# A change to a kernel

A Trainium2 kernel in Tile. Each change is traced through the code before it is run; then its result is given, and at the end why.

## The inputs

From the reference program:

~~~python
D_MODEL = 1024
BATCH = 1
SEQ = 2048
DEPTH = 1
CHUNK = 64
MEM_LEN = 256
FOX_HEADS = 8
FOX_HEAD_DIM = 64
FOX_WIDTH = FOX_HEADS * FOX_HEAD_DIM
POOL_WIDTH = D_MODEL - FOX_WIDTH
POOL_WINDOWS = (2, 4, 8, 16)
POOL_GROUPS = len(POOL_WINDOWS)
POOL_GROUP_DIM = POOL_WIDTH // POOL_GROUPS
IN_COLS = 3 * FOX_WIDTH + POOL_WIDTH + FOX_HEADS
MEM_HEADS = 4
MEM_HEAD_DIM = 128
MEM_WIDTH = MEM_HEADS * MEM_HEAD_DIM
D_FF = ((-(-8 * D_MODEL // 3) + 255) // 256) * 256
Q_BLOCK = 128
EPS = 1e-6
kernel_name = "fox_pool_hybrid_encoder"
_drawn_inputs = setup_inputs
def setup_inputs(seed: int = 0) -> dict:
    key = jax.random.key(seed)
    ks = jax.random.split(key, 24)
    f32 = jnp.float32
    D = D_MODEL
    def nrm(k, shape, fan_in):
        return jax.random.normal(k, shape, f32) * (fan_in ** -0.5)
    def gain(k, shape):
        return 1.0 + 0.05 * jax.random.normal(k, shape, f32)
    return {
        "x": jax.random.normal(ks[0], (BATCH, SEQ, D), f32),
        "mem": jax.random.normal(ks[1], (BATCH, MEM_LEN, D), f32),
        "g_mix": gain(ks[2], (DEPTH, D)),
        "w_in": nrm(ks[3], (DEPTH, D, IN_COLS), D),
        "b_forget": 3.0 + 0.5 * jax.random.normal(ks[4], (DEPTH, FOX_HEADS), f32),
        "g_q_fox": gain(ks[5], (DEPTH, FOX_HEAD_DIM)),
        "g_k_fox": gain(ks[6], (DEPTH, FOX_HEAD_DIM)),
        "w_pool": nrm(ks[7], (DEPTH, POOL_GROUPS, POOL_GROUP_DIM, POOL_GROUP_DIM), POOL_GROUP_DIM),
        "pool_scale": gain(ks[8], (DEPTH, POOL_WIDTH)),
        "w_out": nrm(ks[9], (DEPTH, D, D), D),
        "g_mem_q": gain(ks[10], (DEPTH, D)),
        "g_mem_kv": gain(ks[11], (DEPTH, D)),
        "w_mem_q": nrm(ks[12], (DEPTH, D, MEM_WIDTH), D),
        "w_mem_kv": nrm(ks[13], (DEPTH, D, 2 * MEM_WIDTH), D),
        "g_q_mem": gain(ks[14], (DEPTH, MEM_HEAD_DIM)),
        "g_k_mem": gain(ks[15], (DEPTH, MEM_HEAD_DIM)),
        "w_mem_out": nrm(ks[16], (DEPTH, MEM_WIDTH, D), MEM_WIDTH),
        "g_ffn": gain(ks[17], (DEPTH, D)),
        "w_gate_up": nrm(ks[18], (DEPTH, D, 2 * D_FF), D),
        "w_down": nrm(ks[19], (DEPTH, D_FF, D), D_FF),
    }
def setup_inputs(seed=0):
    import zlib
    import numpy as np
    out = dict(_drawn_inputs(seed))
    spreads = {}
    factors = {'g_q_fox': 6.075,
     'g_k_fox': 5.966,
     'g_mem_q': 8.0,
     'g_mem_kv': 8.0,
     'g_q_mem': 8.0,
     'g_k_mem': 8.0,
     'g_ffn': 8.0}
    for name, (base, spread) in spreads.items():
        noise = np.random.default_rng([zlib.crc32(name.encode()), seed]).standard_normal(out[name].shape)
        drawn = base * np.exp(spread * noise) if base else spread * noise
        out[name] = __import__('jax').numpy.asarray(drawn.astype(out[name].dtype))
    for name, factor in factors.items():
        out[name] = (out[name] * factor).astype(out[name].dtype)
    return out
~~~

## The kernel

This version passes the check below. Parts that the changes do not touch are left out, as marked.

~~~python
from contextlib import ExitStack
import concourse.bass as bass
import concourse.tile as tile
from concourse import mybir
from concourse.masks import make_identity
from concourse._compat import with_exitstack
F32 = mybir.dt.float32
F32R = mybir.dt.float32r
AF = mybir.ActivationFunctionType
ALU = mybir.AluOpType
AX = mybir.AxisListType
PSUM = bass.MemoryType.PSUM
DRAM = bass.MemoryType.DRAM
P = 128
S = 2048
D = 1024
KD = D // P
NT = S // P
# ... lines 19 to 21 left out
POOLW = D - FOXW
NG = 4
MEM = 256
MH = 4
# ... lines 26 to 34 left out
def block_kernel(ctx: ExitStack, tc: tile.TileContext, x, xT, memT, cols, rows, w_qkvf, w_p, w_pool, w_out,
                 w_mem_q, w_mem_kv, w_mem_out, w_gu, w_down, g_ffn_row, out):
    nc = tc.nc
    EN = mybir.EngineType
    in_order = lambda *more: tc.manual_schedule(engines={EN.PE, *more})
    act, dve, pool, pe, sp = nc.scalar, nc.vector, nc.gpsimd, nc.tensor, nc.sync
    def opened(stack, name, bufs=1, **kw):
        return stack.enter_context(tc.tile_pool(name=name, bufs=bufs, reuse_waits="tile", **kw))
    def f(ap):
        return ap.bitcast(F32)
    def turned(out, src):
        return pe.transpose(out.bitcast(F32R), src, identr[:])
# ... lines 47 to 49 left out
    def sub_hi(lo, src, hi, eng=None):
        (eng or dve).tensor_tensor(out=lo, in0=src, in1=f(hi), op=ALU.subtract)
    def mm3(ps, st, mv, first, last, goes_on=False):
        (sh, sl), (mh, ml) = st, mv
        pe.matmul(ps, lhsT=sh, rhs=mh, start=first, stop=False, skip_group_check=goes_on)
        pe.matmul(ps, lhsT=sh, rhs=ml, start=False, stop=False, skip_group_check=goes_on)
        pe.matmul(ps, lhsT=sl, rhs=mh, start=False, stop=last, skip_group_check=goes_on)
    def rsqrt(outp, ms, inv_n=None):
        if inv_n is not None:
# ... lines 59 to 66 left out
    sp.dma_start(colt[:], cols)
# ... lines 68 to 71 left out
    pinv = rowt[:, 136:200].rearrange("p (g t) -> p g t", g=NG)
# ... lines 73 to 76 left out
    gffn = cst.tile([P, KD], F32, name="gffn")
# ... lines 78 to 93 left out
    h1d = [dr.tile([P, D], F32, name=f"h1d{n}") for n in range(NT)]
    h2d = [dr.tile([P, D], F32, name=f"h2d{n}") for n in range(NT)]
    wod = [dr.tile([P, D], F32, name=f"wod{n}") for n in range(NG)]
    wqd = [dr.tile([2 * P, MW], F32, name=f"wqd{n}") for n in range(KD // 2)]
# ... lines 98 to 108 left out
    class Slots:
# ... lines 110 to 112 left out
        def take(self, dt):
            n = self.free.pop(0)
# ... lines 115 to 117 left out
    def x_load(b, src=xTk, qs=range(4)):
        while len(xlow) > 4:
            xsl.free.append(xlow.pop(0))
        tiles = []
        for q in qs:
            n, raw = xsl.take(F32)
            sp.dma_start(raw[:], src[:, 2 * q:2 * q + 2, b * B:(b + 1) * B])
            tiles.append((n, raw))
        return tiles
    def x_split(tiles, part=None, qs=range(4), join=True):
        for q in qs:
            n, raw = tiles[q]
            hi = xp.tile([P, 2, B], F32R, tag="xhi", name="xhi", bufs=8)
            act.copy(hi[:], raw[:])
            if part is not None:
# ... lines 133 to 139 left out
            sub_hi(lo[:], raw[:], hi[:])
# ... lines 141 to 145 left out
    def x_parts(tiles):
        return tuple(zip(*(x_part(tiles, k) for k in range(KD))))
    def split_gain(hi, lo, raw, gain):
        act.activation(hi, raw, AF.Copy, scale=gain)
        dve.scalar_tensor_tensor(out=lo, in0=raw, scalar=gain, in1=f(hi), op0=ALU.mult, op1=ALU.subtract)
    def split(hi, lo, raw, gain=None, eng=None):
        if gain is None:
            act.copy(hi, raw)
            sub_hi(lo, raw, hi, eng)
        else:
            split_gain(hi, lo, raw, gain)
    whi = [None] * KD
    wlo = [None] * KD
    wph = [None] * KD
    wpl = [None] * KD
    HIS = 16
    with ExitStack() as c0:
        was = ExitStack()
# ... lines 164 to 178 left out
        first = in_order(EN.DVE, EN.Activation, EN.Pool, EN.SP)
        first.__enter__()
        kv = [[kvp.tile([P, MW], F32, name=f"kv{m}{a}") for a in range(2)] for m in range(2)]
        wk = [None] * KD
        wsl = Slots(wa, [P, WP], "wl", KD)
        w_raw = [None] * KD
        def w_in_hi(k, dt):
            return wa.tile([P, WP], dt, tag=f"wh{k}", name=f"wh{k}", bufs=1)
        def load_kv(k):
            wk[k] = w_in_hi(k, F32)[:, :2 * MW]
            sp.dma_start(wk[k], w_mem_kv[k * P:(k + 1) * P, :])
# ... lines 190 to 196 left out
        def load_w_in(k):
            n, raw = wsl.take(F32) if k < KD - 1 else (None, slab(3))
            w_raw[k] = n, raw[:, :QKVF]
            sp.dma_start(w_raw[k][1], w_qkvf[k * P:(k + 1) * P, :])
# ... lines 201 to 218 left out
        for k in range(KD):
# ... lines 220 to 230 left out
            for m in range(2):
                ms_ = slice(m * P, (m + 1) * P)
                for a in range(2):
                    as_ = slice(a * MW, (a + 1) * MW)
                    mm3(kv[m][a][:], (mh[:, ms_], ml[:, ms_]), (wh[:, as_], wl[:, as_]), k == 0, k == KD - 1)
            if k < 4:
                load_kv(k + 4)
            if k == 1:
                sp.dma_start(rowt[:], rows.partition_broadcast(P))
                load_w_in(0)
            if k == 3:
                for c in range(1, KD):
# ... lines 243 to 251 left out
        sp.dma_start(gffn[:], g_ffn_row.rearrange("(k p) -> p k", p=P))
# ... lines 253 to 256 left out
        mks, msk = ([zp.tile([P, MH, P], F32, tag="st", name="mks", bufs=4) for _ in range(2)] for _ in range(2))
# ... lines 258 to 260 left out
        for n in range(2, 4):
            sp.dma_start(mkvd[n], f(mkv[n]))
# ... lines 263 to 272 left out
        def mem_keys():
            for m in range(2):
                tp = tpp.tile([P, MH, P], F32, tag="tp", name="tp", bufs=3)
                for h in range(MH):
                    pe.transpose(tp[:, h], mks[m][:, h], ident[:])
                ms_ = slice(m * P, (m + 1) * P)
                split_gain(mkh[:, :, ms_], mkl[:, :, ms_], tp[:], gk_mem)
            for n in range(2):
                sp.dma_start(mkvd[n], f(mkv[n]))
        with ExitStack() as c1:
            zpp = opened(xstack, "zpp", space=PSUM)
            def project(i, j, hs, ls, ns, k_outer=False):
                zps = {n: zpp.tile([P, ZC[n + 1] - ZC[n]], F32, tag="z", name="zps", bufs=4) for n in ns}
                ts = slice(j * P, (j + 1) * P)
                for k, n in ([(k, n) for k in range(KD) for n in ns] if k_outer else [(k, n) for n in ns for k in range(KD)]):
                    sl = slice(ZC[n], ZC[n + 1])
                    mm3(zps[n][:], (hs[k][:, ts], ls[k][:, ts]), (whi[k][:, sl], wlo[k][:, sl]), k == 0, k == KD - 1)
# ... lines 290 to 296 left out
            for k in range(2, KD):
# ... lines 298 to 301 left out
            def normed_heads(i, z):
# ... lines 303 to 305 left out
                act.copy(vr[:, :, 0, :], zv)
                sub_hi(vr[:, :, 1, :], zv, vr[:, :, 0, :])
                sp.dma_start(vd[:, :, i, :].rearrange("h p c -> p h c"), vq[:, :1024].rearrange("p (h c) -> p h c", h=H))
# ... lines 309 to 324 left out
            def head_parts(z, qn, rq):
                qf = qn.rearrange("p (h d) -> p h d", d=DH)
                zr = slab(2, dt=F32R)[:].rearrange("p (h a d) -> p h a d", h=2 * H, a=2)
                act.copy(zr[:, :, 0, :], qf)
                sub_hi(zr[:, :, 1, :], qf, zr[:, :, 0, :])
# ... lines 330 to 333 left out
            def to_heads(i, zr, qs):
                for q in qs:
                    st = zp.tile([P, 4, P], F32, tag="st", name="st", bufs=4)
                    tp = tpp.tile([P, 4, P], F32, tag="tp", name="tp", bufs=3)
                    for e in range(4):
                        pe.transpose(tp[:, e, :].bitcast(F32R),
                                     zr[:, 4 * q + e].rearrange("p a d -> p (a d)"), identr[:])
                    act.copy(st[:], tp[:])
                    sp.dma_start(qkT[q][:, :, i * P:(i + 1) * P].rearrange("h p t -> p h t"), st[:])
            wp = opened(lstack, "wp")
            def project_p(hs, ls, zs, ks, gs=range(NG)):
                per = NG // len(zs)
                for k, g in ([(k, g) for k in ks for g in gs] if per == 1 else
                             [(k, g) for g in gs for k in ks]):
                    mm3(zs[g // per][:, g % per], (wph[k][:, g * P:(g + 1) * P], wpl[k][:, g * P:(g + 1) * P]),
                        (hs[k], ls[k]), k == 0, k == KD - 1)
# ... lines 350 to 352 left out
            def load_w_p(k):
# ... lines 354 to 359 left out
                sp.dma_start(w_raw[k], w_p[k * P:(k + 1) * P, :])
# ... lines 361 to 372 left out
            def stat_rows(rbp):
                rb = xp.tile([P, 2, B], F32, tag="xsq", name="rbs", bufs=2)[:, 0]
                act.copy(rb, rbp[:])
                return rb
            def columns(b, zs, rb, prev):
                pT = pt.tile([P, NG, HIS + B], F32, tag="pT", name="pT", bufs=2)
                if prev is None:
# ... lines 380 to 382 left out
                per = NG // len(zs)
# ... lines 384 to 387 left out
            def cumulated():
# ... lines 389 to 416 left out
                sp.dma_start(cd[:], mn[:])
# ... lines 418 to 421 left out
            for b in range(NB):
                hs, ls = x_parts(xt)
                for j in range(2):
# ... lines 425 to 430 left out
                    elif b == NB - 1:
                        for k in range(NPRE, KD):
# ... lines 433 to 448 left out
                    if 2 <= i < 6:
                        sp.dma_start(wod[i - 2][:], w_out[(i - 2) * P:(i - 1) * P, :])
                    elif 6 <= i < 10:
                        sp.dma_start(wqd[i - 6][:], w_mem_q[2 * (i - 6) * P:2 * (i - 5) * P, :])
# ... lines 453 to 466 left out
            zs = [zpp.tile([P, 2, B], F32, tag="z", name="zp", bufs=4) for _ in range(NG)]
# ... lines 468 to 474 left out
            for k in range(NPRE, KD):
# ... lines 476 to 480 left out
            raw_pool = zp.tile([P, NG, P], F32, tag="st", name="wr", bufs=4)
            sp.dma_start(raw_pool[:], w_pool.rearrange("g c d -> c g d"))
            x_split(xt, qs=range(2))
            wop_raw = []
            for g in range(NG):
                wop_raw.append(pt.tile([P, D], F32, tag="xr", name="wr", bufs=4))
                sp.dma_start(wop_raw[g][:], w_out[FOXW + g * P:FOXW + (g + 1) * P, :])
            project_p(*nxt, zs, range(NPRE, KD))
# ... lines 489 to 491 left out
            first.__exit__(None, None, None)
    cdr = cd[:].rearrange("(h i) t -> h (i t)", h=H)
    def load_values(h):
        v = hp.tile([P, NT, P], F32R, tag="v", name="v", bufs=2)
        sp.dma_start(f(v[:]), vd[h])
        return v
    def load_head(h, pl, queue=sp):
# ... lines 499 to 506 left out
    with xstack:
# ... lines 508 to 512 left out
        wpT = [wp2.tile([P, NG, P], F32R, name=f"wpT{c}") for c in "hl"]
        def turn_w_pool():
            tp = tpp.tile([P, NG, P], F32, tag="tp", name="tp", bufs=3)
            for g in range(NG):
                pe.transpose(tp[:, g], raw_pool[:, g], ident[:])
            for g in range(NG):
                split_gain(wpT[0][:, g], wpT[1][:, g], tp[:, g], pscale[:, g:g + 1])
        def fold_w_pool():
            for a in range(2):
                for g in range(NG):
# ... lines 523 to 526 left out
        def windows(b, pT):
            cur = pT
            mixed = pt.tile([P, NG, B], F32, tag="mixed", name="mixed")
            for st in range(NG):
                sh = 1 << st
                lead = 2 * sh - 1
                nx = pt.tile([P, NG, HIS + B], F32, tag=f"s{st % 2}", name=f"s{st}")
# ... lines 534 to 544 left out
        def mixed_parts(mixed):
            mxh = pt.tile([P, NG, B], F32R, tag="mxh", name="mxh", bufs=2)
            mxl = pt.tile([P, NG, B], F32R, tag="mxl", name="mxl", bufs=2)
            act.copy(mxh[:], mixed[:])
            sub_hi(mxl[:], mixed[:], mxh[:])
            return mxh, mxl
        def out_pool(b, mxh, mxl):
            for j in range(2):
                i = 2 * b + j
                ts = slice(j * P, (j + 1) * P)
                if b < NB - 1:
                    xr = pt.tile([P, D], F32, tag="xr", name="xr", bufs=4)[:]
                    sp.dma_start(xr, x[i * P:(i + 1) * P, :])
                else:
                    xr = x_last[:, j]
                for a in range(2):
                    ps = tpp.tile([P, 512], F32, tag="tp", name="oo", bufs=3)
                    for g in range(NG):
                        mm3(ps[:], (mxh[:, g, ts], mxl[:, g, ts]), (wop[g, a][0][:], wop[g, a][1][:]),
                            g == 0, g == NG - 1)
                    as_ = slice(a * 512, (a + 1) * 512)
                    dve.tensor_tensor(out=xr[:, as_], in0=ps[:], in1=xr[:, as_], op=ALU.add)
                (pool if b < NB - 1 else sp).dma_start(h1d[i][:], xr)
        with in_order():
            mixed, mxs, wop = {}, {}, {}
            for n in range(NB + 2):
                if 0 < n < NB:
                    hs, ls = nxt
                    zs = [zpp.tile([P, 2, B], F32, tag="z", name="zp", bufs=4) for _ in range(2)]
                    project_p(hs, ls, zs, range(KD), range(2))
                    if n == 1:
                        to_heads(NT - 1, zr, range(4))
                        turn_w_pool()
                    if n + 1 < NB:
                        rbp = stat_bcast(diag)
                    project_p(hs, ls, zs, range(KD), range(2, 4))
                    if n + 1 < NB:
                        xt = x_load(n + 1)
                        x_split(xt)
                    pT = columns(n, zs, rb, pT)
                    if n + 1 < NB:
                        rb = stat_rows(rbp)
                    if n <= 3:
                        next(cum)
                if n + 1 < NB:
                    nxt = x_parts(xt)
                if n == 5:
                    head0 = load_head(0, hpa)
                if n == NB:
                    lstack.close()
                    hp = opened(hps, "hp")
                    x_last = hp.tile([P, 2, D], F32, tag="v", name="xr", bufs=2)
                    sp.dma_start(x_last[:], x[(NT - 2) * P:, :].rearrange("(j p) c -> p j c", p=P))
                    v0 = load_values(0)
                if n == 2:
                    fold_w_pool()
                if n - 2 >= 0:
                    out_pool(n - 2, *mxs.pop(n - 2))
                if 0 <= n - 1 < NB:
                    mxs[n - 1] = mixed_parts(mixed.pop(n - 1))
                if n == 0:
                    rb = stat_rows(stat_bcast(stat_diag(1)))
                if n + 2 < NB:
                    diag = stat_diag(n + 2)
                if n < NB:
                    mixed[n] = windows(n, pT)
                if n == 1:
                    for a in range(2):
                        for g in range(NG):
                            wop[g, a] = split_part(wq_, wop_raw[g][:, a * 512:(a + 1) * 512], f"wop{g}{a}")
    LEAD, LAG = 22, 3
    EX, X2, INV = 7, 2, 2
    BACK, SCALE, ADDED = 22, 12, 8
    SHARE, RECIP = 8, 4
    rest, last_parts = [], []
    hpb = opened(hps, "hpb")
    wof, wq, cats = {}, {}, {}
    def load_cat(i):
        c = (wdp.tile([P, NT, P], F32R, tag="wd", name="v", bufs=1) if i == 1 else
             hp.tile([P, NT, P], F32R, tag="v", name="v", bufs=2))
        cats[i] = c[:, :NG], c[:, NG:2 * NG], f(c[:, 2 * NG:3 * NG])
        sp.dma_start(cats[i][2], catT[i // 4][:, i % 4 * P:(i % 4 + 1) * P].rearrange("(k p) t -> p k t", p=P))
    def split_cat(i):
        hi, lo, raw = cats[i]
        dve.tensor_copy(hi, raw)
        sub_hi(lo, raw, hi)
    with ExitStack() as c0:
        spool = opened(c0, "spool")
        tpool = opened(c0, "tpool")
        sps = opened(c0, "sps", space=PSUM)
        tps = opened(c0, "tps", space=PSUM)
        aps = opened(c0, "aps", space=PSUM)
        due = []
        def later(n, fn):
            due.append([n, fn])
        def tick():
            for e_ in due:
                e_[0] -= 1
            for e_ in [e_ for e_ in due if e_[0] <= 0]:
                due.remove(e_)
                e_[1]()
        def row_tile(b, g, dt):
            n, w_ = f"s{b}g{g}", min(1024, 512 * (b + 1) - 1024 * g)
            t_ = spool.tile([P, 4 * w_ + 2], dt, tag=n, name=n, bufs=1)
            if dt == F32R:
                dve.memset(f(t_[:, 4 * w_:]), 0.0)
            return t_[:, :4 * w_].rearrange("p (q c) -> p q c", q=4)
        def score_items(unit):
            h, b = unit["u"]
            qs, kh, kl, cb, v = unit["head"]
            unit["l"] = l = tpool.tile([P, 4, 2], F32, tag="l", name="l", bufs=4)
            pool.memset(l[:], 0.0)
            unit["exps"] = [[], []]
            tiles = [row_tile(b, g, F32) for g in range(b // 2 + 1)]
            for q in range(4):
                i = 4 * b + q
                n = (i + 1) * P
                s = [t_[:, q] for t_ in tiles]
                cm = hp.tile([P, 512], F32, tag="cm", name="cm", bufs=3)
                w_ = (q + 1) * P
                pool.affine_select(out=cm[:, :w_], in_=cb[:, 512 * b:512 * b + w_], pattern=[[-1, w_]],
                                   compare_op=ALU.is_ge, fill=BIG, base=q * P, channel_multiplier=1)
                mx = tpool.tile([P, 5], F32, tag="mx", name="mx", bufs=8)
                for c in range(b + 1):
                    w = min(512, n - 512 * c)
                    wn = max(256, w)
                    cs = slice(512 * c, 512 * c + w)
                    ps = sps.tile([P, 512], F32, tag="s", name="sps", bufs=3)
                    for a, kk in enumerate((kh, kl)):
                        pe.matmul(ps[:, :wn], lhsT=qs[:, i * P:(i + 1) * P], rhs=kk[:, 512 * c:512 * c + wn],
                                  start=(a == 0), stop=(a == 1))
                    dve.tensor_tensor_reduce(out=s[c // 2][:, 512 * (c % 2):512 * (c % 2) + w], in0=ps[:, :w], in1=(cm[:, :w] if c == b else cb[:, cs]),
                                             scale=1.0, scalar=BIG, op0=ALU.add, op1=ALU.min, accum_out=mx[:, c:c + 1])
                    if c == b:
                        ng = mx[:, 4:5] if b else mx[:, 0:1]
                        if b:
                            later(3, lambda mx=mx, ng=ng: dve.tensor_reduce(out=ng, in_=mx[:, :b + 1], axis=AX.X,
                                                                             op=ALU.min))
                        def expo(s=s, l=l, q=q, ng=ng, n=n, g=0):
                            v_ = s[g][:, :min(1024, n - 1024 * g)]
                            unit["exps"][g].append(act.activation(v_, v_, AF.Exp, bias=ng, scale=-1.0,
                                                                  accum_out=l[:, q, g:g + 1]))
                        later(EX, expo)
                        if n > 1024:
                            later(EX + X2, lambda expo=expo: expo(g=1))
                    yield True
            later(EX + X2 + INV, lambda: inverse(unit))
        def inverse(unit):
            h, b = unit["u"]
            l = unit["l"]
            li = tpool.tile([P, 4], F32, tag="li", name="li", bufs=8)
            pool.tensor_tensor(out=li[:], in0=l[:, :, 0], in1=l[:, :, 1], op=ALU.add)
            def turned_over():
                dve.reciprocal(li[:], li[:])
                sp.dma_start(ld[4 * h + b], li[:])
                later(BACK - RECIP, lambda: inverse_back(unit))
            later(RECIP, turned_over)
        def inverse_back(unit):
            h, b = unit["u"]
            unit["lb"] = lbs = tpool.tile([P, 512], F32, tag="lbs", name="lbs", bufs=3)
            sp.dma_start(lbs[:], ld[4 * h + b].rearrange("t q -> (t q)").partition_broadcast(P))
        def finish(unit, acc):
            h, b = unit["u"]
            fo = tpool.tile([P, 512], F32, tag="fo", name="fo", bufs=3)
            if h < H - 1:
                act.copy(fo[:], acc[:])
            else:
                act.copy(fo[:DH], acc[DH:])
                dve.tensor_tensor(out=fo[:DH], in0=acc[:DH], in1=fo[:DH], op=ALU.add)
            later(SCALE, lambda: scale(unit, fo))
        def scale(unit, fo):
# ... lines 716 to 720 left out
            (sp if h < H - 1 else pool).dma_start(cat, fo[:DH])
# ... lines 722 to 724 left out
        def value_items(unit):
# ... lines 726 to 736 left out
            def step(flush=False):
                for e_ in list(wait):
                    e_[0] -= 1
                    if e_[0] < 0 or flush:
                        wait.remove(e_)
                        weighted(*e_[1])
            for j in range(nk):
# ... lines 744 to 749 left out
                tp = tps.tile([P, 512], F32, tag="tp", name="tp", bufs=3)
                for q in range(q0, 4):
                    t_ = turned(tp[:, q * P:(q + 1) * P], rows[:, q, j % 8 * P:(j % 8 + 1) * P])
# ... lines 753 to 762 left out
                if nchunk[0] % SHARE == 0 and 0 < j < nk - 4 and not (h == H - 1 and b >= 2):
                    lag += 2
                    pf = tpool.tile([P, 512], F32, tag="pf", name="pf", bufs=2)
                    act.copy(pf[:], tp[:])
                    pool.tensor_tensor(out=ph[:], in0=pf[:], in1=ones[:, 0:1].to_broadcast([P, 512]), op=ALU.mult)
                    sub_hi(pl[:], pf[:], ph[:], pool)
                else:
                    act.copy(ph[:, sl], tp[:, sl])
                    sub_hi(pl[:, sl], tp[:, sl], ph[:, sl])
# ... lines 772 to 784 left out
        def load_w_of():
            for n, (hi, lo) in enumerate(halves(hpa)):
                g, a = n // 2, n % 2
                wof[g, a] = hi, lo
                sp.dma_start(f(lo), wod[g][:, a * 512:(a + 1) * 512])
                later(10 + 4 * n, lambda hi=hi, lo=lo: split(hi, lo, f(lo), eng=pool))
        def load_w_q():
            for n, (hi, lo) in enumerate(halves(hpb)):
                wq[n] = hi, lo
                sp.dma_start(f(lo), wqd[n // 2][n % 2 * P:(n % 2 + 1) * P, :])
# ... lines 795 to 816 left out
        with in_order(EN.DVE, EN.Activation):
            sg, vg = all_scores(), all_values()
            lead, more = 0, True
            while True:
                if more and lead < LEAD:
                    n = next(sg, None)
                    more = n is not None
                    lead += more
                else:
                    n = next(vg, None)
                    if n is None:
# ... lines 828 to 838 left out
    def turn(bank, src, n, hi, lo, gain=None, after=None):
        for q in range(0, n, 4):
            tp = bank()
            for e_ in range(4):
                if after is None:
                    pe.transpose(tp[:, e_], src[:, q + e_], ident[:])
                else:
                    needs(turned(tp[:, e_], src[:, q + e_]), after)
            if gain is None:
                act.copy(hi(q), tp[:])
                sub_hi(lo(q), tp[:], hi(q))
            else:
                act.activation(hi(q), tp[:], AF.Copy, scale=gain)
                dve.scalar_tensor_tensor(out=lo(q), in0=tp[:], scalar=gain, in1=f(hi(q)), op0=ALU.mult,
                                         op1=ALU.subtract)
    FT = 512
    hTd = [dr.tile([KD, P, FT], F32, name=f"hTd{n}") for n in range(S // FT)]
# ... lines 856 to 865 left out
        hi, lo = (slab(2 * (n % 2) + c, (hpa, hpb)[n // 2], F32R) for c in range(2))
        ops[op] = [(hi[:, j * FT:(j + 1) * FT], lo[:, j * FT:(j + 1) * FT]) for j in range(4)]
    def token_ops(ps_, j, raw, names, eng=dve):
        x11, x12, x21, x22 = raw
        for n, x_ in enumerate(raw):
            sp.dma_start(x_, hTd[2 * ps_ + n // 2][j + 4 * (n % 2)])
        tt = lambda o, p_, q_, op, e_=dve: e_.tensor_tensor(out=o, in0=p_, in1=q_, op=op)
# ... lines 873 to 882 left out
        yield
        tt(x11, x22, x11, ALU.subtract)
        put("s2", x11)
        put("s1", x22)
        put("s3", x21)
        tt(x12, x12, x11, ALU.subtract, eng)
        put("s4", x12)
        yield
    LATE = 4
    def turn_normed(i, q, hn, tp, st, after=None):
        for e_ in range(4):
            src = hn[:, e_ * P:(e_ + 1) * P]
            if after is None:
                pe.transpose(tp[:, e_], src, ident[:])
            else:
                needs(turned(tp[:, e_], src), after)
        dve.tensor_tensor(out=st[:], in0=tp[:], in1=gffn[:, q:q + 4].unsqueeze(2).to_broadcast([P, 4, P]), op=ALU.mult)
        pool.dma_start(hTd[i // 4][q:q + 4, :, i % 4 * P:(i % 4 + 1) * P].rearrange("k p t -> p k t"), st[:])
    def raw_in_v(j):
        v = hp.tile([P, 4, FT], F32, tag="v", name="xraw", bufs=2)
        return [v[:, n] for n in range(4)]
    places = []
    def word_pair():
        if not places:
            places.extend(range(8))
        t_ = pair_place(places.pop(0))
        return t_[:, 0], t_[:, 1]
    def weights_raw(t, pl, tag):
        raw = pl.tile([P, KD, 2, P], F32, tag=tag, name="graw", bufs=2 if tag == "v" else 1)
        sp.dma_start(raw[:], w_gu[t].rearrange("p (k a c) -> p k a c", k=KD, a=2))
        return raw
    def weight_ops(raw):
        b = {(kh, a): raw[:, 4 * kh:4 * kh + 4, a] for kh in range(2) for a in range(2)}
        quad = lambda v: v.rearrange("p (k c) -> p k c", k=4)
        sum_ = lambda n: quad(hp.tile([P, FT], F32, tag="cm", name=n, bufs=3)[:])
        w = {}
        def put(nm, v):
            w[nm] = hi, lo = word_pair()
            split(quad(hi), quad(lo), v)
        sub = lambda o, p_, q_: dve.tensor_tensor(out=o, in0=p_, in1=q_, op=ALU.subtract)
        put("b11", b[0, 0])
        put("b21", b[1, 0])
        t1 = sum_("t1")
        sub(t1, b[0, 1], b[0, 0])
        t2 = sum_("t2")
        sub(t2, b[1, 1], t1)
        put("t2", t2)
        put("t1", t1)
        sub(b[0, 1], b[1, 1], b[0, 1])
        put("t3", b[0, 1])
        sub(b[1, 0], b[1, 0], t2)
        put("t4", b[1, 0])
        put("b22", b[1, 1])
        return w
    wwp = opened(hps, "wwp")
    wdp = opened(hps, "wdp")
    last_pair = []
    def pair_place(n):
        return (last_pair[0] if n == 7 else wwp).tile([P, 2, 512], F32R, tag=f"ww{n}", name=f"ww{n}", bufs=1)
    with ExitStack() as c0:
        ptp = opened(c0, "ptp")
        h1p = opened(c0, "h1p")
        w4 = opened(c0, "w4")
        tk = opened(c0, "tk")
        bigp = opened(c0, "bigp", space=PSUM)
        def h1t(i):
            h1 = h1p.tile([P, D], F32, tag="h1", name="h1", bufs=6)
            sp.dma_start(h1[:], h1d[i][:])
            return h1
        h1s = {}
        def load_tile(i):
            h1s[i] = h1t(i)
            for c in (i, i + 1):
                if c < NT and c not in cats:
                    load_cat(c)
                    split_cat(c)
        def out_fox(i, a):
            h1, (hi, lo, _) = h1s[i], cats[i]
            ps = bigp.tile([P, 512], F32, tag="mm", name="mmps", bufs=2)
            for g in range(NG):
# ... lines 963 to 974 stand in the diff
                junk = ptp.tile([P, D + 16], F32, tag="pm1", name="junk", bufs=1)[:, :D]
            else:
                junk = hTl.rearrange("p k t -> p (k t)")
            ms = tk.tile([P, 1], F32, tag="hms", name="hms", bufs=2)
            act.activation(junk, h1[:], AF.Square, scale=1.0 / 32.0, accum_out=ms[:])
# ... lines 980 to 986 stand in the diff
            for k in range(KD):
                mm3(ps[:], (hTh[:, k], hTl[:, k]), wq[k], k == 0, k == KD - 1)
            mqt = ptp.tile([P, MW + 16], F32, tag="mq", name="mq", bufs=1)
            mq = mqt[:, :MW].rearrange("p (h d) -> p h d", h=MH)
            act.activation(mqt[:, :MW], ps[:], AF.Copy, scale=r[:])
            sq = hp.tile([P, MH, P], F32, tag="cm", name="mqsq", bufs=3)
            act.activation(sq[:], mq, AF.Square)
            ms4 = tk.tile([P, MH], F32, tag="ms4", name="ms4", bufs=2)
            dve.tensor_reduce(out=ms4[:], in_=sq[:], axis=AX.X, op=ALU.add)
            r4 = tk.tile([P, MH], F32, tag="r4", name="r4", bufs=2)
            rsqrt(r4[:], ms4[:], 1.0 / P)
            done = pool.tensor_tensor(out=mq, in0=mq, in1=r4[:].unsqueeze(2).to_broadcast([P, MH, P]), op=ALU.mult)
            return viewed(ptp, "mq", MW, pool).rearrange("p (h d) -> p h d", h=MH), done
        def query_t(mq, done):
            mqt = pair_place(4)[:].rearrange("p a (h t) -> p a h t", h=MH)
            mqh, mql = mqt[:, 0], mqt[:, 1]
            transposed(mq, MH, lambda q: mqh, lambda q: mql, gqm[:], after=done)
            return mqh, mql
        def softmax(i, mqh, mql, late):
            sc = bigp.tile([P, MH, MEM], F32, tag="sc", name="scps", bufs=1)
            for h in range(MH):
                mm3(sc[:, h], (mqh[:, h], mql[:, h]), (mkh[:, h], mkl[:, h]), True, True)
            ng = tk.tile([P, MH], F32, tag="ng4", name="ng4", bufs=2)
            dve.tensor_reduce(out=ng[:], in_=sc[:], axis=AX.X, op=ALU.max, negate=True)
            pmt = ptp.tile([P, D + 16], F32, tag=f"pm{i % 2}", name="pm", bufs=1)
            pm = pmt[:, :D].rearrange("p (h m) -> p h m", h=MH)
            l4 = tk.tile([P, MH], F32, tag="l4", name="l4", bufs=2)
            for h in range(MH):
                act.activation(pm[:, h], sc[:, h], AF.Exp, bias=ng[:, h:h + 1], scale=1.0, accum_out=l4[:, h:h + 1])
            dve.reciprocal(l4[:], l4[:])
            eng = dve if late else pool
            done = eng.tensor_tensor(out=pm, in0=pm, in1=l4[:].unsqueeze(2).to_broadcast([P, MH, MEM]), op=ALU.mult)
            return viewed(ptp, f"pm{i % 2}", D, eng), done
        def weights_tm(pm, done, pTh, pTl, j):
            ts = slice(j * P, (j + 1) * P)
            transposed(pm.rearrange("p (n t) -> p n t", n=2 * MH), 2 * MH,
                       lambda q: pTh[:].rearrange("p h m t -> p (h m) t")[:, q:q + 4, ts],
                       lambda q: pTl[:].rearrange("p h m t -> p (h m) t")[:, q:q + 4, ts], tag="mo" if j else "tp",
                       after=done)
        def mem_values(pTh, pTl):
            moh, mol = (pair_place(n)[:].rearrange("p a (h t) -> p (a h) t", t=B) for n in (5, 6))
            for h2 in range(2):
                mo = bigp.tile([P, 2, B], F32, tag="mo", name="mops", bufs=2)
                for e_ in range(2):
                    h = 2 * h2 + e_
                    hs_ = slice(h * P, (h + 1) * P)
                    for m in range(2):
                        mm3(mo[:, e_], (mvh[:, m, hs_], mvl[:, m, hs_]), (pTh[:, h, m], pTl[:, h, m]), m == 0, m == 1)
                act.copy(moh[:, 2 * h2:2 * h2 + 2], mo[:])
                sub_hi(mol[:, 2 * h2:2 * h2 + 2], mo[:], moh[:, 2 * h2:2 * h2 + 2])
            return moh, mol
        def mem_out(i, h1, mo, a):
            ts = slice((i % 2) * P, (i % 2 + 1) * P)
            as_ = slice(a * 512, (a + 1) * 512)
            ps = bigp.tile([P, 512], F32, tag="mm", name="mmps", bufs=2)
            for k in range(MH):
                mm3(ps[:], (mo[0][:, k, ts], mo[1][:, k, ts]), (wm[k, a][0][:], wm[k, a][1][:]),
                    k == 0, k == MH - 1)
            dve.tensor_tensor(out=h1[:, as_], in0=ps[:], in1=h1[:, as_], op=ALU.add)
            if a == 1:
                pool.dma_start(h2d[i][:], h1[:])
                if i >= NT - LATE:
                    return
                last = i == NT - 5
                hn = (h1p.tile([P, D], F32, tag="h1", name="hn", bufs=6) if last else
                      ptp.tile([P, D + 16], F32, tag=f"pm{i % 2}", name="hn", bufs=1))[:, :D]
                ms = tk.tile([P, 1], F32, tag="fms", name="fms", bufs=2)
                act.activation(hn, h1[:], AF.Square, scale=1.0 / 32.0, accum_out=ms[:])
                r = tk.tile([P, 1], F32, tag="fr", name="fr", bufs=2)
                rsqrt(r[:], ms[:])
                done = act.activation(hn, h1[:], AF.Copy, scale=r[:])
                hns[i] = (hn, None) if last else (viewed(ptp, f"pm{i % 2}", D, pool), done)
        hns = {}
        def ffn_turn(i):
            hn, after = hns.pop(i)
            own = h1p.tile([P, KD, P], F32, tag="h1", name="hst", bufs=6) if i == NT - 5 else None
            for q in range(0, KD, 4):
                turn_normed(i, q, hn[:, q * P:(q + 4) * P], bigp.tile([P, 4, P], F32, tag="tp", name="tp2", bufs=2),
                            own[:, q:q + 4] if own is not None else hp.tile([P, 4, P], F32, tag="cm", name="hst", bufs=3),
                            after)
        def token_steps():
            for j in range(4):
                yield from token_ops(0, j, raw_in_v(j), SLABS)
        todo = token_steps()
        tokens = lambda n: [next(todo, None) for _ in range(n)]
        with in_order(EN.SP):
            qd, mqd, qtd, pmd, pts, mod = {}, {}, {}, {}, {}, {}
            load_cat(1)
            split_cat(1)
            for n in range(2):
                load_tile(n)
                for a in range(2):
                    out_fox(n, a)
            qd[0] = query(h1s[0], True)
            for job in last_parts:
                job()
            mkv = [pair_place(n)[:].rearrange("p a c -> p (a c)") for n in range(4)]
            mkh, mkl = (t_.rearrange("p (h m) -> p h m", h=MH) for t_ in mkv[:2])
            mvh, mvl = (t_.rearrange("p (m c) -> p m c", m=2) for t_ in mkv[2:])
            wm = {}
            for n in range(NT + 1):
                if n < NT:
                    mqd[n] = query_norm(*qd.pop(n))
                if n - 5 in hns and n < NT:
                    ffn_turn(n - 5)
                ahead = n < 4
                i = n + 2 if ahead else n + 1
                if i < NT and i not in h1s:
                    load_tile(i)
                    if not ahead:
                        for a in range(2):
                            out_fox(i, a)
                if n < 2:
                    for e_ in range(2 * n, 2 * n + 2):
                        sp.dma_start(f(mkv[e_]), mkvd[e_])
                elif n < 4:
                    for h in range(2 * n - 4, 2 * n - 2):
                        for a in range(2):
                            wm[h, a] = hi, lo = [w4.tile([P, 512], F32R, name=f"wm{h}{a}{c}") for c in "hl"]
                            raw = hp.tile([P, 512], F32, tag="cm", name="wmr", bufs=3)
                            sp.dma_start(raw[:], w_mem_out[h * P:(h + 1) * P, a * 512:(a + 1) * 512])
                            split(hi[:], lo[:], raw[:])
                i = n - 3
                if i % 2 == 1 and 0 <= i < NT:
                    mod[i // 2] = mem_values(*pts.pop(i // 2))
                if n == NT - 1:
                    for op in SLABS:
                        slab_op(op)
                if n == NT:
                    head_raw = weights_raw(0, wdp, "wd")
                if n >= NT - 1:
                    tokens(1)
                i = n - 1
                if 0 <= i < NT:
                    pmd[i] = softmax(i, *qtd.pop(i), i >= NT - 3)
                i = n - 2
                if 0 <= i < NT:
                    if i % 2 == 0:
                        pts[i // 2] = [ptp.tile([P, MH, 2, B], F32R, tag=t, name=t, bufs=1) for t in ("pTh", "pTl")]
                    weights_tm(*pmd.pop(i), *pts[i // 2], i % 2)
                if n >= NT - 1:
                    tokens(1)
                i = n - 4
                if ahead:
                    out_fox(n + 2, 0)
# ... lines 1132 to 1138 stand in the diff
                    mem_out(i, h1s.pop(i), mod[i // 2], 1)
                if n < NT:
                    qtd[n] = query_t(*mqd.pop(n))
                if n >= NT - 1:
                    tokens(1)
            out_mem = lambda i, a: mem_out(i, h1s[i], mod[i // 2], a)
            out_mem(NT - 3, 0)
            tokens(1)
            weights_tm(*pmd.pop(NT - 1), *pts[NT // 2 - 1], 1)
            out_mem(NT - 3, 1)
            mod[NT // 2 - 1] = mem_values(*pts.pop(NT // 2 - 1))
            ffn_turn(NT - 5)
            tokens(1)
            places.extend((0, 1, 2, 3, 4, 5, 6, 7))
            head = weight_ops(head_raw)
            for i in range(NT - 2, NT):
                for a in range(2):
                    out_mem(i, a)
    with hps, ExitStack() as c0:
        fb = opened(c0, "ffb")
        fps = opened(c0, "fps", space=PSUM)
        last_pair.append(fb)
        temp = lambda n: fb.tile([P, FT], F32, tag="t", name=n, bufs=14)[:]
        bank = lambda n: fps.tile([P, FT], F32, tag=f"bk{n}", name=f"bk{n}", bufs=1)[:]
        OPS = ("x11", "x12", "s2", "s1", "s3", "s4", "x22")
        def late_ops():
            for op in ("s4", "s3", "x22"):
                ops[op] = [tuple(fb.tile([P, FT], F32R, tag=f"{op}{c}{j}", name=f"{op}{c}{j}", bufs=1)[:]
                                 for c in "hl") for j in range(4)]
        def load_late(op):
            late_raw[op] = [temp("xr") for _ in range(4)]
            for j in range(4):
                sp.dma_start(late_raw[op][j], hTd[1][j + 4] if op == "x22" else late_d[op][j][:])
        def put_late(op):
            for j in range(4):
                split(*ops[op][j], late_raw[op][j])
        late_raw = {}
        def late_tile(i):
            halves = [temp("h2") for _ in range(2)]
            ms = fb.tile([P, 2], F32, tag="fms", name="fms", bufs=2)
            for a, hv in enumerate(halves):
                sp.dma_start(hv, h2d[i][:, a * FT:(a + 1) * FT])
                act.activation(bank(6 + a), hv, AF.Square, scale=1.0 / 32.0, accum_out=ms[:, a:a + 1])
            pool.tensor_tensor(out=ms[:, 0:1], in0=ms[:, 0:1], in1=ms[:, 1:2], op=ALU.add)
            r = fb.tile([P, 1], F32, tag="fr", name="fr", bufs=2)
            rsqrt(r[:], ms[:, 0:1])
            for hv in halves:
                act.activation(hv, hv, AF.Copy, scale=r[:])
            def turn_(a):
                turn_normed(i, 4 * a, halves[a], bank(6 + a).rearrange("p (k t) -> p k t", k=4),
                            fb.tile([P, 4, P], F32, tag="hst", name="hst", bufs=1))
            return turn_
        def down_sums(k):
            raw = down_raw.pop(k)
            b11, b12, b21, b22 = (raw[:, n] for n in range(4))
            sub = lambda o, p_, q_: pool.tensor_tensor(out=o, in0=p_, in1=q_, op=ALU.subtract)
            t3 = temp("t3")
            sub(t3, b22, b12)
            sub(b12, b12, b11)
            sub(b22, b22, b12)
            sub(b21, b21, b22)
            for nm, v in (("t3", t3), ("t1", b12), ("t2", b22), ("t4", b21)):
                pool.dma_start(wsum[k][nm][:], v)
        down_raw = {}
        def load_down(k):
            down_raw[k] = raw = wdp.tile([P, 4, FT], F32, tag="wd", name="wdr", bufs=1)
            for c in range(2):
                sp.dma_start(raw[:, 2 * c:2 * c + 2],
                             w_down[:, (2 * k + c) * P:(2 * k + c + 1) * P, :].rearrange("a p c -> p a c"))
        def act_sums(ps_, k, blocks, names):
            to = lambda nm: act_sum[ps_][k][nm]
            for nm in names:
                p_, q_, op = dict(s3=("a11", "a21", ALU.subtract), s1=("a21", "a22", ALU.add),
# ... lines 1212 to 1215 left out
        def product(ps, wop, xop, first):
            for j in range(4):
                cs = slice(j * P, (j + 1) * P)
                mm3(ps, (wop[0][:, cs], wop[1][:, cs]), ops_now[xop][j], first and j == 0, j == 3, not first)
        def gate_up(ps_, between, follow, head, turned=0):
            prev = None
            blocks = {}
            for t in range(NF + 1):
                cur = None
                if t < NF:
# ... lines 1226 to 1230 left out
                    a, b, c = (bank(3 * ((t + turned) % 2) + n) for n in range(3))
# ... lines 1232 to 1234 left out
                    act.copy(s1, a)
# ... lines 1236 to 1263 left out
                if cur:
                    product(a, w["t2"], "s2", False)
                    cur["s2"] = temp("s2")
                    act.copy(cur["s2"], a)
# ... lines 1268 to 1272 left out
                    act.copy(cur["s3"], a)
                    dve.tensor_tensor(out=cur["s3"], in0=b, in1=cur["s3"], op=ALU.add)
                prev = cur
        def down(ps_, between):
# ... lines 1277 to 1287 left out
            for n, (xs, wsrc, banks, begins, to) in enumerate(products):
# ... lines 1289 to 1297 left out
                def residual(j):
                    o = temp("o")
                    rows_, cs = place(j)
                    sp.dma_start(o, h2d[rows_.start // P][:, cs])
# ... lines 1302 to 1310 left out
                for k in range(NK):
# ... lines 1312 to 1317 left out
                    sp.dma_start(raw[:, m], xs(k))
                    sp.dma_start(raw[:, m + 1], wsrc(k))
# ... lines 1320 to 1337 left out
        with in_order(EN.SP):
# ... lines 1339 to 1350 left out
            def next_ops(j):
# ... lines 1352 to 1356 left out
                for _ in token_ops(1, j, [raw[:, n] for n in range(4)], OPS):
                    pass
            for ps_ in range(2):
# ... lines 1360 to 1362 left out
                for _ in after:
                    pass
def _laid_out(inp):
# ... lines 1366 to 1368 left out
    pinv = np.zeros((NG, 16), np.float32)
    for g in range(NG):
# ... lines 1371 to 1373 left out
    gu = a["w_gate_up"][0].reshape(KD, P, 2, NF, P)
# ... lines 1375 to 1378 left out
    arr = {
# ... lines 1380 to 1385 left out
        "w_gu": gu.transpose(3, 1, 0, 2, 4).reshape(NF, P, KD * 2 * P),
# ... lines 1387 to 1390 left out
def kernel(**inputs):
# ... lines 1392 to 1398 left out
    args.append(nc.dram_tensor("out_0_dram", (S, D), F32, kind="ExternalOutput").ap())
# ... lines 1400 to 1402 left out
    return r.results[0]["out_0_dram"].reshape(1, S, D)
~~~

## The check

Each version is built for the chip and then run in the instruction-level simulator with its race detector on. The run must end, and the outputs must be finite and agree with the reference within bounds. A version can fail by a data race, a semaphore race, a deadlock, NaN or inf, wrong values, a read of memory that it has not written, or a refusal by the build. The simulator fills memory that was never written with NaN and refuses most reads of bytes that still belong to an earlier tile. Tile gives a tile its slot at its first write; tiles of one tag take their slots in the order in which the code first writes them, while other ready work may be reordered; a deadlock over slots is found when the kernel is built. The race detector takes semaphore waits and drains, with what follows from them, as order. Queue order serves between TensorE's matmuls and transposes, except in the row-tile case below; on another engine it does not order a compute instruction's write after an earlier compute instruction's read, whatever the distance. It also counts as data races, when nothing orders them, two engines on one PSUM bank and 32-partition quadrant, reads included; two matmuls from different row tiles of one tiling mode into one bank and quadrant; and two Pool instructions in which different Q7 cores both read or both write the same 16 partitions, the cores being counted from each operand's start partition. A wait on an engine's compute instruction covers its earlier compute instructions. Most reads of SBUF or PSUM bytes last written under another tensor's name are refused, padding included.

## Change 1, to the kernel above

~~~diff
--- before.py
+++ after.py
@@ -963,12 +963,17 @@
                 mm3(ps[:], (hi[:, g], lo[:, g]), wof[g, a], g == 0, g == NG - 1)
             as_ = slice(a * 512, (a + 1) * 512)
             dve.tensor_tensor(out=h1[:, as_], in0=ps[:], in1=h1[:, as_], op=ALU.add)
+            if a == 1 and i > 0:
+                h1rs[i] = h1r = tk.tile([P, D], F32R, tag="h1r", name="h1r", bufs=1)
+                sp.dma_start(f(h1r[:]), h1[:])
+        h1rs = {}
         def transposed(src, n, hi, lo, gain=None, tag="tp", after=None):
             turn(lambda: bigp.tile([P, 4, P], F32, tag=tag, name="tp2", bufs=2), src, n, hi, lo, gain, after)
-        def query(h1, first=False):
+        def query(h1, first=False, h1r=None):
             hT = wdp.tile([P, 2, KD, P], F32R, tag="wd", name="hT", bufs=1)
             hTh, hTl = hT[:, 0], hT[:, 1]
-            turn_h = lambda: transposed(h1[:].rearrange("p (k d) -> p k d", k=KD), KD, lambda q: hTh[:, q:q + 4],
+            if first:
+                turn_h = lambda: transposed(h1[:].rearrange("p (k d) -> p k d", k=KD), KD, lambda q: hTh[:, q:q + 4],
                                         lambda q: hTl[:, q:q + 4])
             if first:
                 turn_h()
@@ -980,7 +985,12 @@
             r = tk.tile([P, 1], F32, tag="hr", name="hr", bufs=3)
             rsqrt(r[:], ms[:])
             if not first:
-                turn_h()
+                for q in range(0, KD, 4):
+                    tp = bigp.tile([P, 4, P], F32, tag="tp", name="tp2", bufs=2)
+                    for e_ in range(4):
+                        turned(tp[:, e_], h1r[:, (q + e_) * P:(q + e_ + 1) * P])
+                    act.copy(hTh[:, q:q + 4], tp[:])
+                    sub_hi(hTl[:, q:q + 4], tp[:], hTh[:, q:q + 4])
             return r, hTh, hTl
         def query_norm(r, hTh, hTl):
             ps = bigp.tile([P, 512], F32, tag="mm", name="mmps", bufs=2)
@@ -1132,7 +1142,7 @@
                 elif i < NT:
                     mem_out(i, h1s[i], mod[i // 2], 0)
                 if n + 1 < NT:
-                    qd[n + 1] = query(h1s[n + 1])
+                    qd[n + 1] = query(h1s[n + 1], False, h1rs.pop(n + 1))
                 if ahead:
                     out_fox(n + 2, 1)
                 elif i < NT:
~~~

### Trace

**Step 1. The hunks.**
- Hunk 1, `out_fox`: for `a == 1 and i > 0` a tile `h1r`, `[P, D]` F32R, tag `h1r`, `bufs=1`, is added to pool `tk` and filled by `sp.dma_start(f(h1r[:]), h1[:])`. The dict `h1rs` holds it.
- Hunk 1, `query`: new argument `h1r`; `turn_h` is defined only under `first`.
- Hunk 2: for `not first`, `turn_h()` becomes eight `turned` transposes of `h1r` slices into PSUM tag `tp`, followed by `act.copy` and `sub_hi` into `hTh` and `hTl`.
- Hunk 3: the call passes `h1rs.pop(n + 1)`.

**Step 2. Is each pop preceded by its store?**
- Prologue: `out_fox(0, 1)` stores nothing and `out_fox(1, 1)` stores 1. `query(h1s[0], True)` takes the `first` path and needs no entry.
- n=0: `out_fox(2, 0)`, then `query` pops 1, then `out_fox(2, 1)` stores 2.
- n=3: `query` pops 4, then `out_fox(5, 1)` stores 5.
- n=4: `i = 5` is already in `h1s`, so nothing is stored, and `query` pops 5.
- n=5: `load_tile(6)` and both halves of `out_fox(6, a)` store 6, and it is popped in the same trip.
- n=14: 15 is stored and popped. At n=15 `n + 1 < NT` is false.

Every key exists, and at most one entry is live at a time.

**Step 3. Can one slot of `h1r` deadlock PE and SP, which are kept in order?**
The write of tile 2 comes after the eight transposes of tile 1 in program order, since `query` stands before `out_fox(n + 2, 1)`. From n=5 the previous readers are in the trip before. The SP copy waits on the DVE add. That add waits on PE matmuls whose operands come from earlier SP loads: `load_tile(i)` precedes `out_fox(i, a)`. No edge points backwards in program order, so there is no cycle.

**Step 4. Do the bytes of `h1` change under the copy?**
The copy reads `h1[:]` after both halves were added. The next writer of `h1s[i]` is `mem_out(i, h1, mo, 0)`, at trip n = i + 4. That is a tracked write after a tracked read of the same tile, so a semaphore orders it. `ACT` Square and the copy both only read. The read is also under the tile's own name, and all D columns were written: the DMA in `h1t` fills 1024 columns and the adds cover 0:512 and 512:1024.

**Step 5. Are the operands legal, and is the value right?**
`f(h1r[:])` makes the DMA F32 to F32, hence no cast; the Trainium skill's DMA page reserves casts for the GpSimd queue, and this one is on SP. `turned` bitcasts the PSUM output to F32R and uses `identr`, with an F32R source, the same dtypes as in `turned(tp[:, q * P:(q + 1) * P], rows[...])`. Slice `(q + e_) * P` with q in {0, 4} and e_ in 0..3 covers k = 0..7, the same order as `src[:, q + e_]`. A `tp` tile is 4·128·4 = 2048 B, one bank, as before. `act.copy` and `sub_hi` repeat the `gain is None` branch of `turn`. The result layout is unchanged.

**Step 6. Does `turn_h` stay bound?**
It is defined under `if first:` and called under `if first:`. The only other call was removed.

**Step 7. Does SBUF have 4096 more bytes per partition?**
The tile is 1024·4 = 4096 B, in a pool open beside many large ones, so the total is formed from the printed tags live in this block.
- `hp`: `v` is 16·128·4 = 8192, times 2 = 16384; `cm` is 2048·3 = 6144. Sum 22528.
- `hpa`: `wof[g, a]` has eight (hi, lo) pairs of 512 columns, 16·2048 = 32768.
- `hpb`: `wq[n]` for eight k, likewise 32768.
- `wwp`: `ww0` to `ww6` (n == 7 goes to `last_pair`), 2·512·4 = 4096 each, 28672.
- `wdp`: `wd`, 8192.
- `ptp`: `pm0` and `pm1` at (1024+16)·4 = 4160 each, 8320; `mq` at 528·4 = 2112; `pTh` and `pTl` at 4·2·256·4 = 8192 each, 16384. Sum 26816.
- `h1p`: 6·4096 = 24576.
- `w4`: `wm{h}{a}{c}` has 4·2·2 = 16 tiles of 2048, 32768.
- `tk` before the change: 2+3+2+2+2+2+2+2 = 17 small slots; padded to 32 B they make 544.

Running total: 22528 + 32768 + 32768 = 88064; + 28672 = 116736; + 8192 = 124928; + 26816 = 151744; + 24576 = 176320; + 32768 = 209088; + 544 = 209632.

**Step 8. What is the limit, and are these pools really open together?**
The Trainium skill's SBUF page gives 224 KiB active on trn2 less 16 KiB for the DMA descriptor scratch, about 208 KiB, which is 212992 B. `hp`, `hpb`, `wwp` and `wdp` are opened on `hps`, which closes only at `with hps, ...` after this block. `hpa` is still used by `slab_op` and `wof` here. `ptp`, `h1p`, `w4` and `tk` share `c0`. `wof`, `wq`, `wm`, `cats` and the `ww` tiles are all read in this loop, so none of that space can be shared between pools.

Before the change: 209632 plus constants. The constants in use here include `ident` (512 B), `identr` (512 B), `gffn` (32 B) and `rowt` (at least 200 columns, 800 B): 1856, giving 211488, which leaves 1504 B for `colt` and the unseen rest. That agrees with a passing build.

After the change: 209632 + 4096 = 213728 even with no constants, already 736 B over 212992. With the four named constants it is 215584, 2592 B over.

**Step 9. Could a hidden line undo this?**
The declarations of `hpa`, the constants pool and the kernel's build call are left out. Unseen constants only add. Only a smaller scratch set in the unseen build call would lower the sum's excess, and nothing printed shows one.

**Step 10. Weighing.**
The data flow, order, names and dtypes of the new tile all close. The space total does not: about 2.6 KB over at the least with the named constants, against a limit the earlier version nearly fills. It is met at build time, on every schedule, before anything runs. The forecast is that the build refuses the kernel because pool `tk` no longer fits in SBUF.

Verdict before the run: the build refuses it (chance of passing: 12 in 100).

### Result

The version was refused by the build.

~~~text
ValueError: Not enough space for pool "tk" with 4.53125 kb per partition, max_allocated=0 in MemoryType.SB. There was 1.03125 kb per partition left
  Pool allocated at kernel.py:42
  line 1411, in kernel: block_kernel(tc, *args)
~~~

## Trying a fix

Steps 7 and 8 found it: pool `tk` at 4.53125 kb is step 7's 544 B plus the 4096 B of `h1r`, against 1.03125 kb left. The copy needs bytes already held: `hTl`, whose quarters are rewritten only after their transposes, with `junk` moved to `hTh`.

~~~diff
--- before.py
+++ after.py
@@ -964,11 +964,7 @@
             as_ = slice(a * 512, (a + 1) * 512)
             dve.tensor_tensor(out=h1[:, as_], in0=ps[:], in1=h1[:, as_], op=ALU.add)
-            if a == 1 and i > 0:
-                h1rs[i] = h1r = tk.tile([P, D], F32R, tag="h1r", name="h1r", bufs=1)
-                sp.dma_start(f(h1r[:]), h1[:])
-        h1rs = {}
         def transposed(src, n, hi, lo, gain=None, tag="tp", after=None):
             turn(lambda: bigp.tile([P, 4, P], F32, tag=tag, name="tp2", bufs=2), src, n, hi, lo, gain, after)
-        def query(h1, first=False, h1r=None):
+        def query(h1, first=False):
             hT = wdp.tile([P, 2, KD, P], F32R, tag="wd", name="hT", bufs=1)
             hTh, hTl = hT[:, 0], hT[:, 1]
@@ -980,5 +976,7 @@
                 junk = ptp.tile([P, D + 16], F32, tag="pm1", name="junk", bufs=1)[:, :D]
             else:
-                junk = hTl.rearrange("p k t -> p (k t)")
+                h1r = hTl.rearrange("p k t -> p (k t)")
+                sp.dma_start(f(h1r), h1[:])
+                junk = hTh.rearrange("p k t -> p (k t)")
             ms = tk.tile([P, 1], F32, tag="hms", name="hms", bufs=2)
             act.activation(junk, h1[:], AF.Square, scale=1.0 / 32.0, accum_out=ms[:])
@@ -1143,5 +1141,5 @@
                     mem_out(i, h1s[i], mod[i // 2], 0)
                 if n + 1 < NT:
-                    qd[n + 1] = query(h1s[n + 1], False, h1rs.pop(n + 1))
+                    qd[n + 1] = query(h1s[n + 1])
                 if ahead:
                     out_fox(n + 2, 1)
~~~

Pool `tk` returns to 544 B and no pool grows. Each quarter of `hTl` is transposed into PSUM before `sub_hi` overwrites it, and `act.copy` overwrites `junk` in `hTh`. The copy takes the `wd` slot after `query_norm(n)`, which stands earlier in the trip, so no backward wait arises. The risks are a build rule on F32R operands or an untracked overlap in `hT`; similar F32 loads into F32R tiles already pass. Chance of passing: 82 in 100.

The patched version passed the check.

The pass confirms that the space was the fault and that the copy and the F32R transposes work from `hTl`; it was not run on a chip. The patch cures the fault. It gives up the early copy: the copy now waits for `query_norm(n)`, where `h1r` needed no `hT` slot. The pieces that the try calls quarters are halves: `hTl[:, q:q + 4]` is four of `KD` = 8 blocks. No other line of change 1 adds space.

## Why change 1 failed

A pool has to fit in the SBUF that the pools already open leave, whatever the order of the instructions in it. The rule comes from the message; the roughly 208 KiB usable that the Trainium skill's SBUF page gives agrees. Before the change the transposes read `h1` directly, so `tk` held only small statistics and fitted with 512 B to spare.

On a chip. The build refuses this version, so no program exists and nothing reaches a chip.

The trace in hindsight. The forecast was right, and steps 7 and 8 decided it. The message puts the excess at 3584 B against step 8's 2592 B, so, if step 8's limit is the build's, allocations that step 8 did not count take another 992 B, within the 1504 B that it left for them.

Step 4 is false in one detail: "at trip n = i + 4" holds only up to i = 12. Tiles 13 to 15 are written by `out_mem` after the loop; its conclusion stands.

The size of `hpa` and `hpb` rested on left-out declarations, and step 9's doubt about a smaller scratch is settled by the refusal. The patched version bears out the values that step 5 expected of the copy and the transposes. The separate slot of `h1r` and its order, step 3, were not run.

To carry over. When a change adds a tile to a pool or makes one larger, sum every pool that is open together with it in bytes, padding and constants included, against the usable SBUF. Look too for a dead part of an existing tile, and check that its bytes are not overwritten before the new read.
